# Modulated transformer block: sliding-window and differential attention, gated convolutional feed-forward

A Trainium2 kernel in Tile, and a series of changes to it. Each change is traced through the code, then its result is given.

The kernel processes 512 tokens of width 1024 through an adaptively modulated norm, two attention branches, a gated merge, a convolutional feed-forward block and a final norm. Most large products run as `mm3`: each fp32 operand is split into a high and a low F32R part by ScalarE and VectorE, and TensorE adds three products into one of eight PSUM banks, tagged `f`, `s`, `t` and `v`. For each differential head, `diff_values` squares the head's output, `stats` turns the sums into reciprocal roots, scaled by -2, stored in four columns of `cols`, `to_rows` transposes these and broadcasts them through DRAM into `rb`, and `spread` multiplies. Weight tiles stream in by DMA while `fill` advances queued matmul work and `after` delays the norm steps by a count of steps. Tile orders conflicting accesses to tiles, with `issue_after` and priorities shaping the order of issue.

## The inputs

The reference program's inputs, by name, type and shape:

~~~text
x: float32 [1, 512, 1024]
c: float32 [1, 1024]
w_ada: float32 [1, 1024, 6144]
b_ada: float32 [1, 6144]
norm1_g: float32 [1, 1024]
w_in: float32 [1, 1024, 4352]
swa_sinks: float32 [1, 8]
diff_lambda: float32 [1, 4, 64]
diff_subln_g: float32 [1, 128]
w_branch_swa: float32 [1, 512, 1024]
w_branch_diff: float32 [1, 512, 1024]
w_out: float32 [1, 1024, 1024]
norm2_g: float32 [1, 1024]
w_up: float32 [1, 1024, 5632]
conv_w: float32 [1, 3, 2816]
conv_b: float32 [1, 2816]
w_down: float32 [1, 2816, 1024]
final_g: float32 [1024]
~~~

## The kernel

This version passes the check below. Parts that the changes do not touch are left out, as marked.

~~~python
from contextlib import ExitStack
import concourse.bass as bass
import concourse.tile as tile
from concourse import mybir
from concourse.masks import make_identity
from concourse._compat import with_exitstack
F32 = mybir.dt.float32
F32R = mybir.dt.float32r
AF = mybir.ActivationFunctionType
ALU = mybir.AluOpType
PSUM = bass.MemoryType.PSUM
P = 128
D = 1024
S = 512
KT = D // P
NT = S // P
DFF = 2816
FT = DFF // P
EPS = 1e-6
NEG = -1e30
LAM_INIT = 0.2
SWA_PAIRS = 4
DIFF_HEADS = 4
WB = 3
HP = 100000
ST = 6
ADA_LATE = 180
ADA_EVERY = 5
G1_AT = 12
M5_AT = 4
STAT_LAG = (6, 6, 6, 6)
ROW_LAG = (17, 17, 16, 17)
NORM_LAG = (36, 36, 36, 26)
VA_AT = 5
SWA_FILL = (2, 1, 6, 2, 2, 2, 2, 5, 0)
DIFF_FILL = (3, 2, 4, 2)
NCOL = 161
G1COL = NCOL + 16
G2COL = NCOL + 24
TILE_QA, TILE_QD, TILE_KD, TILE_GA, TILE_GD = -2, 2, 6, 10, 18
@with_exitstack
def kernel_body(
# ... lines 43 to 46 left out
    columns: bass.AP,
    w_ada_0: bass.AP,
    w_ada_t: bass.AP,
    w_first: bass.AP,
    w_tiles: bass.AP,
# ... lines 52 to 60 left out
):
# ... lines 62 to 64 left out
    def pool(name, bufs=1, space=None, stack=ctx):
        kw = {} if space is None else {"space": space}
        return stack.enter_context(tc.tile_pool(name=name, bufs=bufs, reuse_waits="tile", **kw))
    cpool = pool("const")
    big = pool("big")
    wp = pool("w")
    ps = pool("ps", space=PSUM)
    dp = pool("rows", space=bass.MemoryType.DRAM)
    def bank(tag, bufs, shape, name, dt=F32):
        return ps.tile(shape, dt, tag=tag, bufs=bufs, name=name)
    def fbank(name):
        return bank("f", 2, [P, S], name)
    def sbank(name, shape=(P, S)):
        return bank("s", 3, list(shape), name)
    def tbank(name, shape=(P, S)):
        return bank("t", 2, list(shape), name)
    def vbank(name, shape=(P, S)):
        return bank("v", 1, list(shape), name)
    def raw_tile(shape, name):
        return wp.tile(shape, F32, tag="raw", bufs=4, name=name)
    def to_rows(dst, lo, n, name):
        turned = vbank(name, (P, P))
        nc.tensor.transpose(turned, cols[:, lo + n - P : lo + n], ident)
        part = cpool.tile([32, P], F32, tag="part", name=name + "p")
        with tc.high_priority(offset=2 * HP):
            nc.scalar.copy(part, turned[96:])
        d = dp.tile([n, P], F32, name=name + "d")
        nc.gpsimd.dma_start(d, part[32 - n :])
        nc.gpsimd.dma_start(dst, d.rearrange("k q -> (k q)").partition_broadcast(P))
    casts, lows, recent = [None], [None], [None, None]
    def split_pair(raw, shape, name):
        hi = wp.tile(shape, F32R, tag="whi", bufs=WB, name=name + "_h")
        lo = wp.tile(shape, F32R, tag="wlo", bufs=WB, name=name + "_l")
        casts[0], lows[0] = split(hi, lo, raw)
        recent[:] = recent[1:] + lows
        return hi, lo
    def split(hi, lo, src):
        return nc.scalar.copy(hi, src), nc.vector.tensor_sub(lo, src, hi.bitcast(F32))
    def mm3(o, lh, ll, rh, rl, start, stop):
        nc.tensor.matmul(o, lh, rh, start=start, stop=False)
        nc.tensor.matmul(o, lh, rl, start=False, stop=False)
        nc.tensor.matmul(o, ll, rh, start=False, stop=stop)
    ident = cpool.tile([P, P], F32, name="ident")
    make_identity(nc, ident)
    ones = cpool.tile([P, P], F32, name="ones")
    nc.gpsimd.memset(ones, 1.0)
    warm = cpool.tile([P, 1], F32, name="warm")
    nc.vector.memset(warm, 0.0)
    nc.scalar.activation(warm, warm, AF.Exp)
    hold = cpool.tile([P, 1], F32, name="hold")
    mhalf = cpool.tile([P, 4], F32, name="mhalf")
    nc.gpsimd.memset(mhalf, -0.5)
    cols = cpool.tile([P, NCOL + 64], F32, name="cols")
    nc.scalar.dma_start(cols[:, :NCOL], columns)
    ccol, bsh, bsc1 = cols[:, 0:8], cols[:, 8:16], cols[:, 16:24]
    blate, n1g, n2g = cols[:, 24:56], cols[:, 56:64], cols[:, 64:72]
    cv, sublnc = cols[:, 72:160], cols[:, 160:161]
    sink = cpool.tile([P, 8], F32, name="sink")
    lamv = cpool.tile([P, 4, 64], F32, name="lamv")
    root_in = [None]
    def rstd_start(ssq, n, d, wpool, plus=None):
        ms = wpool.tile([P, n], F32, tag="rs_a", bufs=3, name="ms")
        if plus is None:
            nc.vector.tensor_scalar(ms, ssq, 1.0 / d, EPS, ALU.mult, ALU.add)
        else:
            root_in[0] = nc.vector.scalar_tensor_tensor(ms, ssq, 1.0 / d, plus, ALU.mult, ALU.add)
        r0 = wpool.tile([P, n], F32, tag="rs_c", bufs=3, name="r0")
        nc.gpsimd.tensor_tensor(r0, ms, mhalf[:, :n], ALU.pow)
        return ms, r0
    def rstd_end(dst, ms, r0, n, wpool):
        t = wpool.tile([P, n], F32, tag="rs_b", bufs=3, name="rt")
        if n == 1:
            nc.vector.scalar_tensor_tensor(t, r0, r0, ms, ALU.mult, ALU.mult)
        else:
            nc.vector.tensor_mul(t, r0, r0)
            nc.vector.tensor_mul(t, t, ms)
        nc.vector.scalar_tensor_tensor(dst, t, -3.0, r0, ALU.add, ALU.mult)
    def root_start(ssq, d, wpool, plus):
        r0 = wpool.tile([P, 1], F32, tag="rs_c", bufs=3, name="r0")
        nc.scalar.activation(r0, ssq, AF.Sqrt, bias=plus, scale=1.0 / d)
        ms = wpool.tile([P, 1], F32, tag="rs_a", bufs=3, name="ms")
        nc.vector.scalar_tensor_tensor(ms, ssq, 1.0 / d, plus, ALU.mult, ALU.add)
        return ms, r0
    def root_end(dst, ms, r0, wpool):
        nc.vector.reciprocal(r0, r0)
        rstd_end(dst, ms, r0, 1, wpool)
    def root_table(behind):
        nc.scalar.activation(warm, behind, AF.Sqrt, scale=0.0)
    def rstd_m2(dst, ssq, n, d, wpool, plus=None):
        rstd_end(dst, *rstd_start(ssq, n, d, wpool, plus), n, wpool)
    def parts_of(n):
        a = big.tile([P, 6, S], F32R, tag=f"h{n}A", name=f"hT{n}A")
        b = big.tile([P, 2, S], F32R, tag=f"h{n}B", name=f"hT{n}B")
        return [a[:, k] for k in range(6)] + [b[:, k] for k in range(2)]
    hTh, hTl = parts_of("h"), parts_of("l")
    HALVES = (slice(0, S // 2), slice(S // 2, S))
    p1 = ExitStack()
    pp = pool("p1", stack=p1)
    xT = big.tile([P, KT // 2, 2 * S], F32, tag="qa", name="xT")
    adaw, w0, wts = {}, {}, {}
    def load_ada(k):
        if k % 4 < 2:
            adaw[k] = big.tile([P, 2, D], F32, tag=("outh", "outl")[k % 4], name=f"adaw{k}")
        else:
            adaw[k] = pp.tile([P, 2, D], F32, tag="adaw", bufs=2, name=f"adaw{k}")
        for j in (1, 0):
            if k == 0 and j == 0:
                for sl in HALVES:
                    at = slice(2 * sl.start, 2 * sl.stop)
                    nc.sync.dma_start(adaw[0][:, 0, at], w_ada_0[:, at])
            else:
                nc.sync.dma_start(adaw[k][:, j], w_ada_t[(1 - j) * D + k * P : (1 - j) * D + (k + 1) * P, :])
    def load_w0(k):
        w0[k] = raw_tile([P, D], f"w0_{k}")
        nc.sync.dma_start(w0[k], w_first[k])
    def x_of(k):
        return xT[:, k // 2, k % 2 * S : k % 2 * S + S]
    for p in range(KT // 2):
        nc.sync.dma_start(xT[:, p], x_t[p])
    load_ada(0)
    load_w0(0)
    for k in range(1, KT):
        load_ada(k)
        load_w0(k)
    nc.sync.dma_start(sink, swa_sinks[0].partition_broadcast(P))
    nc.sync.dma_start(
        lamv.rearrange("p a b -> p (a b)"), diff_lambda[0].rearrange("a b -> (a b)").partition_broadcast(P)
    )
    acc = [sbank("aka"), sbank("aqa0"), sbank("aqa1"), fbank("av0"), fbank("av1"), vbank("ava"), tbank("av2"), tbank("av3")]
    FEATURES = {0: 0, 5: 1, 1: 2, 2: 3}
    TOKENS = {3: 0, 4: 1, 6: 2, 7: 3}
    man = ExitStack()
    man.enter_context(tc.manual_schedule(engines={nc.vector.engine, nc.scalar.engine, nc.tensor.engine, nc.gpsimd.engine}))
    def keep_warm(n):
        for i in range(n):
            nc.tensor.matmul(acc[5][:, :P], ones, ones, start=True, stop=True)
    qsc = cpool.tile([P, 4], F32, name="qsc")
    for i in range(4):
        nc.gpsimd.memset(qsc[0:64, i : i + 1], 2.0 ** (i - 2))
        nc.gpsimd.memset(qsc[64:128, i : i + 1], 2.0 ** (i + 2))
    dsw = cpool.tile([P, 256], F32, name="dsw")
    nc.gpsimd.iota(dsw, [[1, 256]], base=-128, channel_multiplier=-1, allow_small_or_imprecise_dtypes=True)
    nc.gpsimd.affine_select(dsw, dsw, [[-1, 256]], ALU.is_ge, NEG, base=128, channel_multiplier=1)
    nc.gpsimd.affine_select(dsw, dsw, [[1, 256]], ALU.is_gt, NEG, base=0, channel_multiplier=-1)
    ddf = cpool.tile([P, 512], F32, name="ddf")
    nc.gpsimd.iota(ddf, [[1, 512]], base=-384, channel_multiplier=-1, allow_small_or_imprecise_dtypes=True)
    nc.gpsimd.affine_select(ddf, ddf, [[-1, 512]], ALU.is_ge, NEG, base=384, channel_multiplier=1)
    mean = cpool.tile([P, 32], F32, name="mean")
    nc.gpsimd.memset(mean, 1.0 / P)
    eps = cpool.tile([P, 1], F32, name="eps")
    nc.gpsimd.memset(eps, EPS)
    keep_warm(10)
    cs = cpool.tile([P, 8], F32, name="cs")
    nc.scalar.activation(cs, ccol, AF.Exp, scale=-1.0)
    nc.vector.tensor_scalar_add(cs, cs, 1.0)
    nc.vector.reciprocal(cs, cs)
    nc.vector.tensor_mul(cs, cs, ccol)
    csb = big.tile([P, D], F32, tag="row", name="csb")
# ... lines 223 to 230 left out
    cb = cpool.tile([P, 8], F32, name="cb")
    nc.vector.tensor_mul(cb, bsc1, n1g)
    mods = {k: pp.tile([P, 16], F32, tag="mod", bufs=3, name=f"mod{k}") for k in range(KT)}
    def mod_rows(k, j):
        a = adaw[k][:, j]
        nc.vector.tensor_tensor_reduce(a, a, csb, 1.0, 0.0, ALU.mult, ALU.add, mods[k][:, 2 + j : 3 + j])
    def mod_end(k, sums):
        m = mods[k]
        nc.scalar.activation(m[:, 0:1], sums[0], AF.Identity, bias=cb[:, k : k + 1], scale=n1g[:, k : k + 1])
        nc.scalar.activation(m[:, 1:2], sums[1], AF.Identity, bias=bsh[:, k : k + 1])
    def split_hi(k, sl=slice(0, D)):
        pl, nb = (wp, WB) if k % 2 == 0 else (pp, 2)
        if k not in wts:
            wts[k] = [pl.tile([P, D], F32R, tag=g, bufs=nb, name=f"{g}0{k}") for g in ("whi", "wlo")]
        nc.scalar.copy(wts[k][0][:, sl], w0[k][:, sl])
    def split_lo(k):
        nc.vector.tensor_sub(wts[k][1], w0[k], wts[k][0].bitcast(F32))
    NB = P
    ALL = slice(0, S)
    def head_mod(a0, a1):
        for a in range(a0, a1):
            nc.tensor.matmul(
                acc[3][:, :NB], adaw[0][:, 0, a * P : (a + 1) * P], cs[:, a : a + 1].to_broadcast([P, NB]),
                start=a == 0, stop=a == KT - 1,
            )
    stat = acc[6][:, : NT * NB].rearrange("p (t n) -> p t n", n=NB)
    def sums(p, ts=range(NT)):
        for t in ts:
            nc.tensor.matmul(
                stat[:, t], sqs[p][:, t * P : (t + 1) * P], ones[:, :NB], start=p == 0 and t == 0, stop=True,
                skip_group_check=True,
            )
    sqs = [pp.tile([P, 2 * S], F32, tag="sq", bufs=4, name=f"sq{p}") for p in range(KT // 2)]
    for p in range(KT // 2):
        for hf in range(2) if p >= 2 else (None,):
            sl = ALL if hf is None else HALVES[hf]
            sq, xx = (a.rearrange("p (a s) -> p a s", a=2)[:, :, sl] for a in (sqs[p], xT[:, p]))
            nc.scalar.activation(sq, xx, AF.Square)
            nc.vector.tensor_add(sq[:, 0], sq[:, 0], sq[:, 1])
            sums(p, range(NT) if hf is None else range(2 * hf, 2 * hf + 2))
        if p == 1:
            nc.vector.tensor_copy(csb[:, :S], acc[0])
    root_table(sqs[3][:, 0:1])
    nc.vector.tensor_copy(csb[:, S:], acc[1])
    def shift_half(hf):
        a = adaw[0][:, 1, hf * S : (hf + 1) * S]
        nc.vector.tensor_tensor_reduce(
            a, a, csb[:, hf * S : (hf + 1) * S], 1.0, 0.0, ALU.mult, ALU.add, mods[0][:, 4 + hf : 5 + hf]
        )
    shift_half(0)
    r0 = pp.tile([P, NT], F32, tag="rs_c", bufs=3, name="r0")
    nc.scalar.activation(r0, stat[:, :, 0], AF.Sqrt, bias=eps, scale=1.0 / D)
    ms = pp.tile([P, NT], F32, tag="rs_a", bufs=3, name="ms")
    nc.vector.tensor_scalar(ms, stat[:, :, 0], 1.0 / D, EPS, ALU.mult, ALU.add)
    nc.vector.reciprocal(r0, r0)
    rst = pp.tile([P, NT], F32, name="rst")
    rstd_end(rst, ms, r0, NT, pp)
    m = mods[0]
    shift_half(1)
# ... lines 290 to 297 left out
    rstb = pp.tile([P, S], F32, name="rstb")
    hfs, tiles = {}, {}
    def scale_x(k, sl=ALL):
        nc.vector.tensor_mul(x_of(k)[:, sl], x_of(k)[:, sl], (rstb if k else acc[7])[:, sl])
    def h_tile(k, which, sl=ALL):
        if k not in hfs:
            hfs[k] = pp.tile([P, S], F32, tag="hf", bufs=2, name=f"hf{k}")
        dst = (hTh[k], hfs[k])[which]
        tiles[k] = nc.scalar.activation(dst[:, sl], x_of(k)[:, sl], AF.Identity, bias=mods[k][:, 1:2], scale=mods[k][:, 0:1])
    def h_low(k):
        tiles[k, 0] = nc.vector.tensor_sub(hTl[k], hfs[k], hTh[k].bitcast(F32))
    def product(k, i, p):
        w, h = ((0, 0), (1, 0), (0, 1))[p]
        start, stop = k == 0 and p == 0, k == KT - 1 and p == 2
        ht = (hTh, hTl)[h][k]
        if i in FEATURES:
            c = FEATURES[i] * P
            nc.tensor.matmul(acc[i], wts[k][w][:, c : c + P], ht, start=start, stop=stop)
        else:
            t = TOKENS[i] * P
            nc.tensor.matmul(acc[i], ht[:, t : t + P], wts[k][w][:, S:], start=start, stop=stop)
    def mm_k(k, part):
        if k < KT - 1:
            for i in (3, 4, 6, 0, 1, 2, 5, 7) if k < 2 else range(8):
                product(k, i, part)
        elif part == 0:
            for i in (0, 3, 1, 5, 2, 4, 6, 7):
                for p in range(3):
                    product(k, i, p)
    keep_warm(3)
    scale_x(0, HALVES[0])
    scale_x(0, HALVES[1])
    for sl in HALVES:
        h_tile(0, 0, sl)
    h_tile(0, 1)
# ... lines 333 to 336 left out
    for k in range(KT):
        n = k + 1
        mm_k(k, 0)
        if n < KT:
# ... lines 341 to 343 left out
            mod_end(n, [mods[n][:, 2 + j : 3 + j] for j in range(2)])
            for sl in HALVES if n == 1 else (ALL,):
                h_tile(n, 0, sl)
            h_tile(n, 1)
# ... lines 348 to 356 left out
    va = big.tile([P, NT, P], F32, tag="kvB", name="va")
    man.close()
    p1.close()
    at = ExitStack()
    ap = pool("att", stack=at)
    qa = big.tile([P, 4, 2, S], F32R, tag="qa", name="qa")
    ka = big.tile([P, 2, 2, S], F32R, tag="kvA", name="ka")
    lower, upper = slice(0, 64), slice(64, P)
    outa = [big.tile([P, 4, S], F32R, tag=f"out{g}", name=f"outa{g}") for g in "hl"]
    def evac(hi, lo, src, scale=None):
        if scale is None:
            nc.scalar.copy(hi, src)
            nc.vector.tensor_sub(lo, src, hi.bitcast(F32))
        else:
            nc.scalar.activation(hi, src, AF.Copy, scale=scale)
            nc.vector.scalar_tensor_tensor(lo, src, scale, hi.bitcast(F32), ALU.mult, ALU.subtract)
    halves = ((lower, upper), (upper, lower))
    def stack(dst, src, scale, soon=HP, high=True, low=True):
        with tc.high_priority(offset=soon) if soon else ExitStack():
            sc = [scale if isinstance(scale, float) else scale[own] for own, _ in halves]
# ... lines 377 to 392 left out
    vv = [big.tile([P, DIFF_HEADS, S], F32R, tag=f"vv{g}", name=f"vv{g}") for g in "hl"]
    vaT = big.tile([P, S], F32, tag="sq2", name="vaT")
# ... lines 395 to 402 left out
    def load_tile(n, name):
        r = raw_tile([P, KT, P], name)
        nc.sync.dma_start(r, w_tiles[n])
        return split_pair(r, [P, KT, P], name)
# ... lines 407 to 432 left out
    def turn_va():
        pv = tbank("pva")
        for t in range(NT):
            nc.tensor.transpose(pv[:, t * P : (t + 1) * P], vaT[:, t * P : (t + 1) * P], ident)
        with tc.high_priority(offset=2 * HP):
            nc.scalar.copy(va.rearrange("p t d -> p (t d)"), pv)
    with tc.issue_after(tiles[KT - 1, 0].ins):
        nsink = cpool.tile([P, 8], F32, name="nsink")
# ... lines 441 to 445 left out
    def prefetch(most=2):
        while units and len(loaded) < most:
            load, run = units.pop(0)
            loaded.append((load(), run))
    def fill(n):
        for _ in range(n):
# ... lines 452 to 471 left out
            if tick[0] >= ADA_LATE and tick[0] % ADA_EVERY == 0:
                next(ada, None)
    def after(n, fn):
        later.append([n, fn])
    def steps(o, wts, rhs, nk, k0=0, cl=slice(0, P)):
        wh, wl = wts
        for k in range(nk):
            mm3(o, wh[:, k, cl], wl[:, k, cl], rhs[0][k0 + k], rhs[1][k0 + k], k == 0, k == nk - 1)
            if k < nk - 1:
                yield
# ... lines 482 to 484 left out
    def swa_scores(i, n0):
        if n0 == 0:
            c = pairs[i] = Pair()
            c.nm, c.lsum, c.es = (
                ap.tile([P, 2, NT], F32, tag=t, bufs=2, name=f"{t}{i}") for t in ("nm", "lsum", "es")
            )
            c.sb = [ap.tile([P, 2, P], F32, tag="st0", bufs=2, name=f"st{i}_0")]
            c.sb += [ap.tile([P, 2, 256], F32, tag="st", bufs=ST, name=f"st{i}_{n}") for n in range(1, NT)]
# ... lines 493 to 530 left out
    def swa_transpose(i, j):
        c = pairs[i]
        pt = ap.tile([P, 1024], F32, tag=("aTh", "aTl")[j], bufs=2, name=f"pT{i}_{j}")
        for b in range(2):
            wb = 512 if b == 0 else 384
            tp = tbank(f"tp{i}_{j}_{b}")
            for m in range(wb // P):
                kb, n = 2 * b + m // 2, 2 * b + m // 2 + m % 2
                off = (kb - max(0, n - 1)) * P
                nc.tensor.transpose(tp[:, m * P : (m + 1) * P], c.sb[n][:, j, off : off + P], ident)
            with tc.high_priority(offset=2 * HP):
                c.copy = c.copies[j] = nc.scalar.copy(pt[:, b * 512 : b * 512 + wb], tp[:, :wb])
        c.pT.append(pt)
    def swa_values(i):
        o = (vbank, sbank)[i % 2](f"oa{i}")
        for kb in (0, 2, 1, 3):
            w = P if kb == 3 else 2 * P
            for j in range(2):
                hd = slice(64 * j, 64 * j + 64)
                nc.tensor.matmul(
                    o[hd, kb * P : kb * P + w], va[:, kb, hd], pairs[i].pT[j][:, kb * 256 : kb * 256 + w],
                    start=kb == 0, stop=kb == 3, skip_group_check=True,
                )
        evac(outa[0][:, i], outa[1][:, i], o)
    heads = {}
    def add_q(i):
        def q(wts):
            o = fbank(f"pqa{i}")
            yield from steps(o, wts, hT, KT)
            stack(qa[:, i], o, qsc[:, i : i + 1])
        units.append((None, q))
    def add_head(h):
        def q(wts):
            t = heads[h] = ap.tile([P, 6, S], F32R, tag="qk", bufs=2, name=f"qk{h}")
            o = fbank(f"pq{h}")
            yield from steps(o, wts, hT, KT)
            stack(t[:, 0:2], o, 2.0 ** (2 * h - 1), HP if h > 1 else HP // 2)
        def k(wts):
            t = heads[h]
            o = fbank(f"pk{h}")
            yield from steps(o, wts, hT, KT)
            double(t[:, 2:6].rearrange("p (j b) s -> p j b s", b=2), o, HP if h > 1 else HP // 2)
        for run, n in ((q, TILE_QD), (k, TILE_KD)):
            units.append((lambda n=n: load_tile(n + h, f"w{n}_{h}"), run))
    AW = 384
    def diff_scores(*ss):
# ... lines 577 to 590 left out
        for s, sps, w in ops:
            h, n = divmod(s, NT)
            mx = ap.tile([P, 2], F32, tag="dmx", bufs=3, name=f"dmx{h}_{n}")
            pm = []
            for m in range(2):
                st = ap.tile([P, w], F32, tag="st", bufs=ST, name=f"sd{h}_{n}_{m}")
                with tc.high_priority(offset=HP):
                    nc.vector.tensor_tensor_reduce(
                        st, sps[m], ddf[:, 512 - w : 512], -(2.0 ** (-2 * (h + 1))), 3e38, ALU.add, ALU.min,
# ... lines 600 to 603 left out
    def diff_softmax(s):
        with tc.high_priority(offset=HP):
            h, n = divmod(s, NT)
            mx, pm = scored[s]
            if n == 0:
                sums[h] = ap.tile([P, 2, NT], F32, tag="dls", bufs=2, name=f"dls{h}")
# ... lines 610 to 619 left out
    def diff_transpose(s):
        h, n = divmod(s, NT)
        if n == 0:
            aTs[h] = [ap.tile([P, 1664], F32R, tag=g, bufs=2, name=f"{g}{h}") for g in ("aTh", "aTl")]
# ... lines 624 to 626 left out
        hi, lo = (a.rearrange("p (b q) -> p b q", q=P)[:, n : 4 * n + 1 : 3] for a in aTs[h])
        with tc.high_priority(offset=HP):
            evac(hi, lo, tp[:, : (n + 1) * P].rearrange("p (k q) -> p k q", q=P))
    emptied, summed = {}, {}
    def diff_values(h):
        aTh, aTl = aTs[h]
        o = vbank(f"od{h}")
        for k in range(NT):
            q0 = k * P
# ... lines 636 to 640 left out
        sq = big.tile([P, S], F32, tag="sq2", name=f"sq{h}")
        of = big.tile([P, S], F32, tag=("kvA", "kvB")[h % 2], name=f"of{h}")
        with tc.high_priority(offset=HP):
            nc.scalar.activation(sq, o, AF.Square)
            emptied[h] = nc.scalar.activation(of, o, AF.Copy, scale=sublnc)
        def stats():
            pss = vbank(f"pss{h}", (P, P))
            for n in range(NT):
                nc.tensor.matmul(pss[32 * n : 32 * n + 32], mean, sq[:, n * P : (n + 1) * P], start=True, stop=True)
            row = cpool.tile([P, P], F32, tag="part", name=f"row{h}")
            with tc.high_priority(offset=HP):
                summed[h] = nc.vector.tensor_copy(row, pss)
            l0, e0 = sums[h][:, 0], sums[h][:, 1]
            nc.gpsimd.tensor_tensor(e0, l0, l0, ALU.mult)
            nc.gpsimd.tensor_scalar_mul(e0, e0, EPS)
            back = dp.tile([NT, P], F32, name=f"back{h}")
            nc.gpsimd.dma_start(back, row[0:P:32])
            ms = ap.tile([P, NT], F32, tag="rs_a", bufs=3, name=f"ms{h}")
            nc.gpsimd.dma_start(ms, back.rearrange("n q -> q n"))
            rs = cols[:, NCOL + NT * h : NCOL + NT * h + NT]
            nc.gpsimd.tensor_tensor(ms, ms, e0, ALU.add)
            r0 = ap.tile([P, NT], F32, tag="rs_c", bufs=3, name="r0")
            nc.gpsimd.tensor_tensor(r0, ms, mhalf, ALU.pow)
            t = ap.tile([P, NT], F32, tag="rs_b", bufs=3, name="rt")
            nc.gpsimd.tensor_tensor(t, r0, r0, ALU.mult)
            nc.gpsimd.tensor_tensor(t, t, ms, ALU.mult)
            nc.gpsimd.tensor_scalar_add(t, t, -3.0)
            nc.gpsimd.tensor_tensor(rs, t, r0, ALU.mult)
            last = h == DIFF_HEADS - 1
            rb = big.tile([P, S], F32, tag="sq2", name="rb3") if last else ap.tile([P, S], F32, tag="rb", name=f"rb{h}")
            def spread():
                with ExitStack() as place:
                    for b in recent:
                        place.enter_context(tc.issue_after(b.ins))
                    if not last:
                        place.enter_context(tc.issue_after(summed[h + 1].ins))
                    nc.vector.tensor_mul(of, of, rb)
                with tc.high_priority(offset=HP), ExitStack() as place:
                    if not last:
                        place.enter_context(tc.issue_after(emptied[h + 1].ins))
                    split(vv[0][:, h], vv[1][:, h], of)
            after(ROW_LAG[h], lambda: to_rows(rb, NCOL + NT * h, NT, f"rs{h}"))
            after(NORM_LAG[h], spread)
        after(STAT_LAG[h], stats)
    def ada_behind(op):
        behind_dve[:] = [op]
        next(ada)
        behind_dve.clear()
    late_mod = cpool.tile([P, 32], F32, name="late_mod")
    def ada_rows():
        for idx in range(32):
            r = raw_tile([P, D], f"ra{idx}")
            nc.sync.dma_start(r, w_ada_t[2 * D + idx * P : 2 * D + (idx + 1) * P, :])
            with ExitStack() as place:
                place.enter_context(tc.high_priority(offset=HP // 2))
                for b in behind_dve or recent:
                    place.enter_context(tc.issue_after(b.ins))
                nc.vector.tensor_tensor_reduce(r, r, csb, 1.0, 0.0, ALU.mult, ALU.add, late_mod[:, idx : idx + 1])
            yield
    pair_w = {}
    def add_gate_a(j):
        def gate(wts):
            o = fbank(f"pga{j}")
            yield from steps(o, wts, hT, KT)
            with tc.high_priority(offset=HP):
                nc.scalar.activation(ta[:, j], o, AF.Tanh, scale=0.5)
        def load():
            if j % 2 == 0:
                r = raw_tile([P, 4, 2 * P], f"wba{j}")
                for a in range(2):
                    nc.sync.dma_start(
                        r[64 * a : 64 * a + 64],
                        wba[256 * a : 256 * a + 256, j * P : (j + 2) * P].rearrange("(i p) n -> p i n", p=64),
# ... lines 714 to 716 left out
        def branch(wts):
            o = fbank(f"pA{j}")
            rhs = [[outa[b][:, k] for k in range(4)] for b in range(2)]
            yield from steps(o, wts, rhs, 4, cl=slice(j % 2 * P, j % 2 * P + P))
            nc.vector.scalar_tensor_tensor(ta[:, j], ta[:, j], 1.0, o, ALU.add, ALU.mult)
        def load_gate():
            with ExitStack() if j else tc.high_priority(offset=HP):
                return load_tile(TILE_GA + j, f"wga{j}")
        units.append((load_gate, gate))
# ... lines 726 to 732 left out
    add_head(1)
    with tc.issue_after(vat_copy.ins):
        fill(SWA_FILL[0])
        swa_scores(0, 0)
        with tc.issue_after(pairs[0].last.ins):
            fill(SWA_FILL[1])
            swa_scores(0, 2)
    with tc.issue_after(pairs[0].last.ins), tc.issue_after(vat_copy.ins):
        with tc.high_priority(offset=HP):
            keep_v(6, (1,))
            keep_v(4, (1,))
# ... lines 744 to 746 left out
        lp = cpool.tile([P, 2, 64], F32, tag="part", name="lp")
        ls = cpool.tile([P, 2], F32, name="ls")
        nlam = cpool.tile([P, 1], F32, name="nlam")
# ... lines 750 to 757 left out
    for i in range(SWA_PAIRS):
# ... lines 759 to 775 left out
        fill(SWA_FILL[7 + i % 2])
    while units or loaded or current:
        fill(1)
    ta = big.tile([P, KT, S], F32, tag="qa", name="ta")
# ... lines 780 to 783 left out
    diff_softmax(1)
    with tc.issue_after(pairs[SWA_PAIRS - 1].copy.ins):
        fill(DIFF_FILL[0])
    for s in range(4 * DIFF_HEADS):
        h, n = divmod(s, NT)
        if n == 3 and h < 2:
            waiting = units[:]
            units.clear()
# ... lines 792 to 817 left out
    def gpart(i, shape, name, dt=F32):
        if i < 2:
            return big.tile(shape, dt, tag=("vvh", "vvl")[i], name=name)
        return bp.tile(shape, dt, tag=f"gT{i}", name=name)
    mg = [[bp.tile([P, 2, S], F32R, tag="gx", bufs=5, name=f"mg{i}{b}") for b in "hl"] for i in range(2)]
    mg += [[bp.tile([P, 2, S], F32R, tag="gx", bufs=5, name="mg2h"), bp.tile([P, 2, S], F32R, tag="y", name="mg2l")]]
    mg += [[bp.tile([P, 2, S], F32R, tag="fgb", name="mg3h"), gpart(5, [P, 2, S], "mg3l", F32R)]]
# ... lines 825 to 833 left out
    def add_gate_d(j):
        def gate(wts):
            o = fbank(f"pgd{j}")
            yield from steps(o, wts, hT, KT)
            tds[j] = tdall[:, j % 3]
            nc.scalar.activation(tds[j], o, AF.Tanh, scale=0.5)
        units.append((lambda: load_tile(TILE_GD + j, f"wgd{j}"), gate))
    def add_merge(j):
        def load():
            if j % 2 == 0:
                r = raw_tile([P, 4, 2 * P], f"wbd{j}")
                nc.sync.dma_start(r, wbd[:, j * P : (j + 2) * P].rearrange("(i p) n -> p i n", p=P))
                if j % 4:
                    wb = bp.tile([P, 2, 4, 2 * P], F32R, tag="m5w", name=f"wbd{j}")
# ... lines 848 to 876 left out
    def brow(dst, src):
        nc.gpsimd.dma_start(dst, src.partition_broadcast(P))
    TAIL = 3
# ... lines 880 to 884 left out
    g2row = big.tile([P, D], F32, tag="row", name="g2row")
# ... lines 886 to 888 left out
    x1 = big.tile([P, NT, D], F32, tag="qa", name="x1")
    for t in range(NT):
        nc.sync.dma_start(x1[:, t], xd[t * P : (t + 1) * P, :])
    def eight(name):
        return [
            [tbank(name + "0"), tbank(name + "1")],
            [fbank(name + "2"), fbank(name + "3")],
            [sbank(name + "4"), sbank(name + "5")],
            [sbank(name + "6"), vbank(name + "7")],
        ]
    def load_rows(src, k, name, gate):
        r = raw_tile([P, D], name)
        nc.sync.dma_start(r, src[k * P : (k + 1) * P, :])
        nc.vector.tensor_mul(r, r, gate)
        return split_pair(r, [P, D], name)
    def tok_proj(acc, lh, ll, wts, nk, done, half_done=None):
        def step(k, t, hfs=(0, 1)):
            wh, wl = wts[k]
# ... lines 907 to 925 left out
    bh = big.tile([P, 3, 4, 256], F32R, tag="hhA", name="bh")
    bl = big.tile([P, 3, 4, 256], F32R, tag="hlA", name="bl")
# ... lines 928 to 936 left out
    def add_and_stat(acc, dst, x, wpool, name):
        ss = []
        for hf in range(2):
            sl = slice(hf * S, (hf + 1) * S)
            nc.vector.tensor_add(dst[:, sl], x[:, sl], acc[hf])
            sq = wpool.tile([P, S], F32, tag="sq2", bufs=1, name=f"sq{name}{hf}")
            s1 = wpool.tile([P, 1], F32, tag="ss2", bufs=8, name=f"ss{name}{hf}")
# ... lines 944 to 947 left out
        rs = wpool.tile([P, 1], F32, tag="rs2", bufs=4, name=f"rs{name}")
        rstd_m2(rs, ss[1], 1, D, wpool, plus=ss[0])
        return rs
    NPR, H = FT // 2, S // 2
    upw = wup.rearrange("(h a p) n -> p h a n", h=2, a=4)
    def upblock(J, m, h):
        c0 = m * DFF + 2 * J * P
        return upw[:, h, :, c0 : c0 + 2 * P]
    early_w = [
        big.tile([P, 2, 4, 256], F32R, tag=g, name=f"early{i}") for i, g in enumerate(("kvA", "kvB", "outh", "outl"))
    ]
    W, R = {}, {}
    def load_raw(dst, blocks):
        nc.sync.dma_start(dst, upblock(*blocks[0]))
        for blk in blocks[1:]:
            nc.gpsimd.dma_start(dst, upblock(*blk), accum_op=ALU.add)
        return dst
    def gx4(name):
        return bp.tile([P, 4, 256], F32, tag="gx", bufs=5, name=name)
    def load_a(J, h):
        R[J, "a1%d" % (h + 1)] = load_raw(raw_tile([P, 4, 256], f"wa{J}_{h}"), [(J, 0, h)])
    def load_s1(J):
        R[J, "s1"] = load_raw(gx4(f"s1_{J}"), [(J, 1, 0), (J, 1, 1)])
    def load_s3(J):
        R[J, "s3"] = load_raw(gx4(f"s3_{J}"), [(J, 1, 0), (J, 0, 0)])
    def load_a22(J):
        R[J, "a22"] = load_raw(gx4(f"a22_{J}"), [(J, 1, 1)])
    SRC = dict(p1="a11", m5="s1", m6="s1", p2="a12", m7="s3", p3="s1", p4="a22")
    def sum_w(J, name):
        src = R[J, SRC[name]]
        nc.vector.tensor_add(src, src, R[J, "a11" if name == "m6" else "a12"])
    def cast_w(J, name):
        W[J, name] = [
            wp.tile([P, 4, 256], F32R, tag=g, bufs=WB, name=f"{name}_{J}_{g}") for g in ("whi", "wlo")
        ]
        nc.scalar.copy(W[J, name][0], R[J, SRC[name]])
    def low_w(J, name):
        hi, lo = W[J, name]
        nc.vector.tensor_sub(lo, R[J, SRC[name]], hi.bitcast(F32))
    def prep(J, name, dst=None):
        if dst is not None:
            W[J, name] = dst
# ... lines 990 to 1009 left out
    m5w = bp.tile([P, 2, 4, 256], F32R, tag="m5w", name="m5w")
# ... lines 1011 to 1014 left out
    tt = [
        big.tile([P, 2, 4, 256], F32R, tag=g, name=f"t{i + 1}") for i, g in enumerate(("kvA", "kvB", "outh", "outl"))
    ]
    b11, b21 = (big.tile([P, 4, 256], F32, tag=f"h{g}B", name=f"braw{n}") for g, n in (("h", "11"), ("l", "21")))
# ... lines 1019 to 1022 left out
    T = dict(
# ... lines 1024 to 1048 left out
    def conv_bias(J, u):
        j = 2 * J + u
        nc.scalar.activation(grow(j), av[J][:, u], AF.Identity, bias=cv[:, 66 + j : 67 + j], scale=cv[:, 44 + j : 45 + j])
    def conv_taps(J, u):
        j, a, cc = 2 * J + u, av[J][:, u], grow(2 * J + u)
        nc.vector.scalar_tensor_tensor(cc[:, 1:], a[:, : S - 1], cv[:, 22 + j : 23 + j], cc[:, 1:], ALU.mult, ALU.add)
        nc.vector.scalar_tensor_tensor(cc[:, 2:], a[:, : S - 2], cv[:, j : j + 1], cc[:, 2:], ALU.mult, ALU.add)
    def conv_gelu(J, u):
        nc.scalar.activation(grow(2 * J + u), grow(2 * J + u), AF.Gelu)
    def conv(J, u):
        conv_bias(J, u)
        conv_taps(J, u)
        conv_gelu(J, u)
    def behind(J, name):
        o = [] if name == "c22" else psum(J, name)
        g2 = g22[:, J % 2] if name in ("m5", "m7", "c22") else None
        if name == "p1":
            av[J] = big.tile([P, 2, S], F32, tag=("hhB", "hlB")[J % 2], name=f"a{J}")
# ... lines 1067 to 1099 left out
    def add_x(t, hf):
        sl = slice(hf * S, (hf + 1) * S)
        nc.vector.tensor_add(x1[:, t, sl], x1[:, t, sl], oacc[t][hf])
    def square2(t, hfs=(0, 1)):
        for hf in hfs:
            sq = big.tile([P, S], F32, tag="sq2", name=f"sqo{t}{hf}")
            ssq[t, hf] = bp.tile([P, 1], F32, tag="ss2", bufs=8, name=f"sso{t}{hf}")
            nc.scalar.activation(sq, x1[:, t, hf * S : (hf + 1) * S], AF.Square, accum_out=ssq[t, hf])
            if hf == 0:
                nc.vector.tensor_scalar(ssq[t, 0], ssq[t, 0], 1.0 / D, EPS, ALU.mult, ALU.add)
    def norm_a(t):
        r2[t] = root_start(ssq[t, 1], D, bp, ssq[t, 0])
    def norm_b(t):
        rs = bp.tile([P, 1], F32, tag="rs2", bufs=4, name=f"rso{t}")
        root_end(rs, *r2[t], bp)
        xns[t] = xnp[t // 2][:, t % 2]
        return rs
    def norm_c(t, rs):
        nc.vector.tensor_scalar_mul(xns[t], x1[:, t], rs)
    def norm_halves(t, rs):
        nc.vector.tensor_scalar_mul(xns[t][:, :S], x1[:, t, :S], rs)
        nc.scalar.activation(xns[t][:, S:], x1[:, t, S:], AF.Copy, scale=rs)
# ... lines 1122 to 1129 left out
    def mod_one(dst, tp, g, kk, on_vector=False):
        k = 2 * g + kk
        if on_vector:
            nc.vector.tensor_scalar(dst[:, kk], tp[:, kk], a2c[:, k : k + 1], s2c[:, k : k + 1], ALU.mult, ALU.add)
        else:
            nc.scalar.activation(dst[:, kk], tp[:, kk], AF.Identity, bias=s2c[:, k : k + 1], scale=a2c[:, k : k + 1])
    def ks(g):
        return slice(2 * (g % 2), 2 * (g % 2) + 2)
    def early(g, part):
        src = (b11, b21)[g // 2][:, ks(g)]
        hi, lo = bh[:, g // 2, ks(g)], bl[:, g // 2, ks(g)]
# ... lines 1141 to 1148 left out
    def hi_t(i, src, q=slice(0, 4)):
        nc.scalar.copy(tt[i][:, 0, q], src[:, q])
    def lo_t(i, src, q=slice(0, 4)):
        nc.vector.tensor_sub(tt[i][:, 1, q], src[:, q], tt[i][:, 0, q].bitcast(F32))
# ... lines 1153 to 1159 left out
    def hi_early(i):
        nc.scalar.copy(W[1, f"p{i}"][0], R[1, f"a1{i}"])
    def lo_early(i, q):
        hi, lo = W[1, f"p{i}"]
        V.tensor_sub(lo[:, q], R[1, f"a1{i}"][:, q], hi[:, q].bitcast(F32))
# ... lines 1165 to 1231 left out
    def grow(j):
        return gT[j // 4][:, j % 4]
    fgb = bp.tile([P, D], F32, tag="fgb", name="fgbr")
    pairs2 = bp.tile([P, 2 * S], F32, tag="y", name="pairs2")
# ... lines 1236 to 1383 left out
    cbuf = [big.tile([P, 2048], F32, tag=g, name=f"chain_{g}") for g in ("kvA", "kvB", "outh", "outl")]
# ... lines 1385 to 1388 left out
    s2 = big.tile([P, NPR, H], F32, tag="hhA", name="s2")
    s4 = big.tile([P, NPR, H], F32, tag="hlA", name="s4")
    second = {g: big.tile([P, 2, S], F32, tag=t, name=f"b22_{g}") for g, t in enumerate(("hhB", "hlB"))}
# ... lines 1392 to 1394 left out
    def wblock(g, a, hf):
        return wd4[:, grp[g][0] : grp[g][1], a, hf * S : (hf + 1) * S]
    def ablock(g, a, hf):
        return gT4[g][:, :, a, hf * H : (hf + 1) * H]
    def streamed(g):
        r = raw_tile([P, grp[g][1] - grp[g][0], S], f"b21_{g}")
        nc.sync.dma_start(r, wblock(g, 1, 0))
        return r
    def seconds(g):
        if g not in second:
            second[g] = raw_tile([P, grp[g][1] - grp[g][0], S], f"b22_{g}")
        nc.sync.dma_start(second[g], wblock(g, 1, 1))
        return second[g]
    def thirds(g):
        return second[g]
    for g in range(len(grp)):
        nc.sync.dma_start(chain[g], wblock(g, 0, 0))
    def chained(g):
        return chain[g]
    def add_s2(g):
        nc.vector.tensor_add(s2[:, grp[g][0] : grp[g][1]], ablock(g, 0, 1), ablock(g, 0, 0))
    def add_s4(g):
        sl = slice(*grp[g])
        nc.vector.tensor_sub(s4[:, sl], s2[:, sl], ablock(g, 1, 0))
    def add_s3(g):
        nc.vector.tensor_sub(ablock(g, 0, 1), s2[:, slice(*grp[g])], ablock(g, 1, 1))
# ... lines 1421 to 1431 left out
    def square(t, hf):
        sq = big.tile([P, S], F32, tag="sq2", name=f"sqd{t}{hf}")
        s1 = bp.tile([P, 1], F32, tag="ss2", bufs=8, name=f"ssd{t}{hf}")
        nc.scalar.activation(sq, x1[:, t, hf * S : (hf + 1) * S], AF.Square, accum_out=s1)
        parts[t, hf] = s1
    def stat_start(t):
        a, b = parts[t, 0], parts[t, 1]
        nc.vector.tensor_scalar(a, a, 1.0 / D, EPS, ALU.mult, ALU.add)
        parts[t] = root_start(b, D, bp, a)
    def stat_end(t):
        rs = bp.tile([P, 1], F32, tag="rs2", bufs=4, name=f"rsd{t}")
        root_end(rs, *parts[t], bp)
        return rs
    def res(t, hf):
        return x1[:, t, hf * S : (hf + 1) * S]
    def gate(hf):
        return g2b[hf]
    def after_pass(name):
        V = nc.vector
# ... lines 1451 to 1463 left out
        elif name == "m7":
# ... lines 1465 to 1469 left out
                def add(u=u):
                    V.tensor_add(res(2 + u, 1), res(2 + u, 1), e2[:, u])
                    square(2 + u, 1)
                yield add
            for u in two:
                def gain(u=u):
                    stat_start(u)
                    V.tensor_mul(e2[:, u], res(2 + u, 1), fgb[:, S:])
                yield gain
            for u in two:
                def row(u=u):
                    nc.scalar.activation(x1[:, u], x1[:, u], AF.Copy, scale=stat_end(u))
                    nc.sync.dma_start(od[u * P : (u + 1) * P, :], x1[:, u])
# ... lines 1483 to 1489 left out
                def add(u=u):
                    V.tensor_add(res(u, 1), res(u, 1), e[:, u])
                    square(u, 1)
# ... lines 1493 to 1499 left out
                def add(u=u):
                    V.tensor_add(res(u, 0), res(u, 0), m1[:, u])
                    square(u, 0)
# ... lines 1503 to 1505 left out
    def last_mul(u, src, sl=slice(0, S)):
        nc.vector.tensor_mul(m1[:, u, sl], src[:, sl], gate(0)[:, sl])
    def last_add(u, sl=slice(0, S)):
        nc.vector.tensor_add(res(2 + u, 0)[:, sl], res(2 + u, 0)[:, sl], m1[:, u, sl])
    def last_square(u, sl=slice(0, S)):
        sq = big.tile([P, S], F32, tag="sq2", name=f"sqe{u}_{sl.start}")
        s1 = bp.tile([P, 1], F32, tag="ss2", bufs=8, name=f"sse{u}_{sl.start}")
        nc.scalar.activation(sq[:, sl], res(2 + u, 0)[:, sl], AF.Square, accum_out=s1)
        return s1
    def partial(s1, plus=EPS):
        nc.vector.tensor_scalar(s1, s1, 1.0 / D, plus, ALU.mult, ALU.add)
        return s1
    def last_final(u, rs, sl=slice(0, S)):
        nc.vector.scalar_tensor_tensor(
            res(2 + u, 0)[:, sl], res(2 + u, 0)[:, sl], rs, fgb[:, :S][:, sl], ALU.mult, ALU.mult
        )
        nc.sync.dma_start(od[(2 + u) * P : (3 + u) * P, :S][:, sl], res(2 + u, 0)[:, sl])
    def last_scale2(u, rs, q, sl=slice(0, S)):
        nc.scalar.activation(res(2 + u, 1)[:, sl], e2[:, u, sl], AF.Copy, scale=rs)
        q.dma_start(od[(2 + u) * P : (3 + u) * P, S:][:, sl], res(2 + u, 1)[:, sl])
    def last_rows(todo):
# ... lines 1527 to 1544 left out
        rs0 = bp.tile([P, 1], F32, tag="rs2", bufs=4, name="rse0")
# ... lines 1546 to 1554 left out
        rs1 = bp.tile([P, 1], F32, tag="rs2", bufs=4, name="rse1")
# ... lines 1556 to 1561 left out
    def prepare(i, g):
# ... lines 1563 to 1565 left out
        wh = wp.tile([P, n, S], F32R, tag="whi", bufs=WB, name=f"{name}wh{g}")
        wl = wp.tile([P, n, S], F32R, tag="wlo", bufs=WB, name=f"{name}wl{g}")
        ax = bp.tile([P, 2, n, H], F32R, tag="gx", bufs=5, name=f"{name}a{g}")
# ... lines 1569 to 1575 left out
        ops[i, g] = ah, al, wh, wl
    def multiply(i, g, u, sl=slice(0, S), o=None, fresh=False):
        name, bank2 = passes[i][:2]
        ah, al, wh, wl = ops[i, g]
# ... lines 1580 to 1589 left out
    NG = len(grp)
    HOLD = 3
    EACH = {3: (0, 2, 2, 2, 1, 1), 4: (0, 0, 1, 1, 2, 2), 5: (0, 0, 2, 2, 2, 2), 6: (0, 0, 2, 2, 3, 3)}
# ... lines 1593 to 1611 left out
_INS = [
# ... lines 1613 to 1615 left out
_OUTS = [((1, 512, 1024), "float32")]
def kernel(**inputs):
# ... lines 1618 to 1639 left out
    for name in _INS:
        a = _np.ascontiguousarray(laid[name])
        arrays[f"in_{name}_dram"] = a
        args.append(nc.dram_tensor(f"in_{name}_dram", a.shape, mybir.dt.from_np(a.dtype), kind="ExternalInput").ap())
    for i, (shape, dtype) in enumerate(_OUTS):
        dt = mybir.dt.from_np(_np.dtype(dtype))
        args.append(nc.dram_tensor(f"out_{i}_dram", shape, dt, kind="ExternalOutput").ap())
# ... lines 1647 to 1651 left out
~~~

## The check

Each version is built for the chip and then run in the instruction-level simulator with its race detector on. The run must end, and the outputs must be finite and agree with the reference within bounds. A version can fail by a data race (a PSUM bank conflict among them), a semaphore race, a deadlock, NaN or inf, wrong values, a read of memory that it has not written, or a refusal by the build. The simulator fills memory that was never written with NaN and refuses most reads of bytes that still belong to an earlier tile. Tile gives a tile its slot at its first write; tiles of one tag take their slots in the order in which the code first writes them, while other ready work may be reordered; a deadlock over slots is found when the kernel is built.

## Change 1, to the kernel above

~~~diff
--- before.py
+++ after.py
@@ -29,8 +29,8 @@
 G1_AT = 12
 M5_AT = 4
 STAT_LAG = (6, 6, 6, 6)
-ROW_LAG = (17, 17, 16, 17)
-NORM_LAG = (36, 36, 36, 26)
+ROW_LAG = (8, 8, 6, 7)
+NORM_LAG = (34, 34, 34, 24)
 VA_AT = 5
 SWA_FILL = (2, 1, 6, 2, 2, 2, 2, 5, 0)
 DIFF_FILL = (3, 2, 4, 2)
@@ -209,8 +209,6 @@
     ddf = cpool.tile([P, 512], F32, name="ddf")
     nc.gpsimd.iota(ddf, [[1, 512]], base=-384, channel_multiplier=-1, allow_small_or_imprecise_dtypes=True)
     nc.gpsimd.affine_select(ddf, ddf, [[-1, 512]], ALU.is_ge, NEG, base=384, channel_multiplier=1)
-    mean = cpool.tile([P, 32], F32, name="mean")
-    nc.gpsimd.memset(mean, 1.0 / P)
     eps = cpool.tile([P, 1], F32, name="eps")
     nc.gpsimd.memset(eps, EPS)
     keep_warm(10)
@@ -261,8 +259,9 @@
                 skip_group_check=True,
             )
     sqs = [pp.tile([P, 2 * S], F32, tag="sq", bufs=4, name=f"sq{p}") for p in range(KT // 2)]
+    HALVES = (slice(0, S // 2), slice(S // 2, S))
     for p in range(KT // 2):
-        for hf in range(2) if p >= 2 else (None,):
+        for hf in range(2) if p == 3 else (None,):
             sl = ALL if hf is None else HALVES[hf]
             sq, xx = (a.rearrange("p (a s) -> p a s", a=2)[:, :, sl] for a in (sqs[p], xT[:, p]))
             nc.scalar.activation(sq, xx, AF.Square)
@@ -644,28 +643,21 @@
             nc.scalar.activation(sq, o, AF.Square)
             emptied[h] = nc.scalar.activation(of, o, AF.Copy, scale=sublnc)
         def stats():
-            pss = vbank(f"pss{h}", (P, P))
+            pss = vbank(f"pss{h}", (P, NT))
             for n in range(NT):
-                nc.tensor.matmul(pss[32 * n : 32 * n + 32], mean, sq[:, n * P : (n + 1) * P], start=True, stop=True)
-            row = cpool.tile([P, P], F32, tag="part", name=f"row{h}")
-            with tc.high_priority(offset=HP):
-                summed[h] = nc.vector.tensor_copy(row, pss)
+                nc.tensor.matmul(pss[:, n : n + 1], sq[:, n * P : (n + 1) * P], ones[:, 0:1], start=True, stop=True)
+            rs = cols[:, NCOL + NT * h : NCOL + NT * h + NT]
             l0, e0 = sums[h][:, 0], sums[h][:, 1]
             nc.gpsimd.tensor_tensor(e0, l0, l0, ALU.mult)
             nc.gpsimd.tensor_scalar_mul(e0, e0, EPS)
-            back = dp.tile([NT, P], F32, name=f"back{h}")
-            nc.gpsimd.dma_start(back, row[0:P:32])
-            ms = ap.tile([P, NT], F32, tag="rs_a", bufs=3, name=f"ms{h}")
-            nc.gpsimd.dma_start(ms, back.rearrange("n q -> q n"))
-            rs = cols[:, NCOL + NT * h : NCOL + NT * h + NT]
-            nc.gpsimd.tensor_tensor(ms, ms, e0, ALU.add)
-            r0 = ap.tile([P, NT], F32, tag="rs_c", bufs=3, name="r0")
-            nc.gpsimd.tensor_tensor(r0, ms, mhalf, ALU.pow)
-            t = ap.tile([P, NT], F32, tag="rs_b", bufs=3, name="rt")
-            nc.gpsimd.tensor_tensor(t, r0, r0, ALU.mult)
-            nc.gpsimd.tensor_tensor(t, t, ms, ALU.mult)
-            nc.gpsimd.tensor_scalar_add(t, t, -3.0)
-            nc.gpsimd.tensor_tensor(rs, t, r0, ALU.mult)
+            with tc.high_priority(offset=HP):
+                ms, r0 = rstd_start(pss, NT, P, ap, plus=e0)
+                summed[h] = root_in[0]
+                t = ap.tile([P, NT], F32, tag="rs_b", bufs=3, name="rt")
+                nc.gpsimd.tensor_tensor(t, r0, r0, ALU.mult)
+                nc.gpsimd.tensor_tensor(t, t, ms, ALU.mult)
+                nc.gpsimd.tensor_scalar_add(t, t, -3.0)
+                nc.gpsimd.tensor_tensor(rs, t, r0, ALU.mult)
             last = h == DIFF_HEADS - 1
             rb = big.tile([P, S], F32, tag="sq2", name="rb3") if last else ap.tile([P, S], F32, tag="rb", name=f"rb{h}")
             def spread():
~~~

Each head's `stats` now sums squares into one column of `pss` per token tile and replaces its DRAM round trip with `rstd_start` on `pss`; the change also shortens `ROW_LAG` and `NORM_LAG` and squares `sqs[2]` whole. Two things are to be checked: whether the four `start=True` matmuls leave every `pss` column complete for `rstd_start`, and whether `summed[h + 1]` is set when `spread` of head `h` looks it up.

`pss` is now `vbank(f"pss{h}", (P, NT))`, and step `n` writes only `pss[:, n : n + 1]`, from `sq[:, n * P : (n + 1) * P]` and `ones[:, 0:1]`. The contraction over 128 partitions ends in that one matmul. The Trainium skill's PSUM page states that a matmul with the first flag clears status bits over the bank and leaves the data it does not write. Step 1 therefore cannot harm column 0, and no column needs a second add. `rstd_start` reads all four columns, so Tile makes it wait for all four matmuls. It scales by 1/128, the value `mean` held, and adds `e0`.

With `plus=e0`, `rstd_start` stores its VectorE instruction in `root_in[0]`, and the next line puts it in `summed[h]`. `STAT_LAG` is 6 for every head, so `stats` of head `h + 1` follows by one head's distance. The fills give at most 28 steps from `stats` of one head to `stats` of the next, against 34 in `NORM_LAG`, which counts from `stats` of head `h`. Head 3 skips the lookup through `last`. The key is there for heads 0 to 2. `rb` has one slot for heads 0 to 2, and a `to_rows` that comes early waits there for the earlier `spread`, which needs nothing from a later `rb`.

Verdict: it passes the check.

Result: the version passed the check.

## Change 2, to the kernel above

~~~diff
--- before.py
+++ after.py
@@ -29,8 +29,8 @@
 G1_AT = 12
 M5_AT = 4
 STAT_LAG = (6, 6, 6, 6)
-ROW_LAG = (17, 17, 16, 17)
-NORM_LAG = (36, 36, 36, 26)
+ROW_LAG = (8, 8, 6, 7)
+NORM_LAG = (34, 34, 34, 24)
 VA_AT = 5
 SWA_FILL = (2, 1, 6, 2, 2, 2, 2, 5, 0)
 DIFF_FILL = (3, 2, 4, 2)
@@ -157,7 +157,6 @@
         b = big.tile([P, 2, S], F32R, tag=f"h{n}B", name=f"hT{n}B")
         return [a[:, k] for k in range(6)] + [b[:, k] for k in range(2)]
     hTh, hTl = parts_of("h"), parts_of("l")
-    HALVES = (slice(0, S // 2), slice(S // 2, S))
     p1 = ExitStack()
     pp = pool("p1", stack=p1)
     xT = big.tile([P, KT // 2, 2 * S], F32, tag="qa", name="xT")
@@ -168,12 +167,8 @@
         else:
             adaw[k] = pp.tile([P, 2, D], F32, tag="adaw", bufs=2, name=f"adaw{k}")
         for j in (1, 0):
-            if k == 0 and j == 0:
-                for sl in HALVES:
-                    at = slice(2 * sl.start, 2 * sl.stop)
-                    nc.sync.dma_start(adaw[0][:, 0, at], w_ada_0[:, at])
-            else:
-                nc.sync.dma_start(adaw[k][:, j], w_ada_t[(1 - j) * D + k * P : (1 - j) * D + (k + 1) * P, :])
+            src = w_ada_t[(1 - j) * D + k * P : (1 - j) * D + (k + 1) * P, :] if k or j else w_ada_0
+            nc.sync.dma_start(adaw[k][:, j], src)
     def load_w0(k):
         w0[k] = raw_tile([P, D], f"w0_{k}")
         nc.sync.dma_start(w0[k], w_first[k])
@@ -209,8 +204,6 @@
     ddf = cpool.tile([P, 512], F32, name="ddf")
     nc.gpsimd.iota(ddf, [[1, 512]], base=-384, channel_multiplier=-1, allow_small_or_imprecise_dtypes=True)
     nc.gpsimd.affine_select(ddf, ddf, [[-1, 512]], ALU.is_ge, NEG, base=384, channel_multiplier=1)
-    mean = cpool.tile([P, 32], F32, name="mean")
-    nc.gpsimd.memset(mean, 1.0 / P)
     eps = cpool.tile([P, 1], F32, name="eps")
     nc.gpsimd.memset(eps, EPS)
     keep_warm(10)
@@ -261,8 +254,9 @@
                 skip_group_check=True,
             )
     sqs = [pp.tile([P, 2 * S], F32, tag="sq", bufs=4, name=f"sq{p}") for p in range(KT // 2)]
+    HALVES = (slice(0, S // 2), slice(S // 2, S))
     for p in range(KT // 2):
-        for hf in range(2) if p >= 2 else (None,):
+        for hf in range(2) if p == 3 else (None,):
             sl = ALL if hf is None else HALVES[hf]
             sq, xx = (a.rearrange("p (a s) -> p a s", a=2)[:, :, sl] for a in (sqs[p], xT[:, p]))
             nc.scalar.activation(sq, xx, AF.Square)
@@ -646,26 +640,31 @@
         def stats():
             pss = vbank(f"pss{h}", (P, P))
             for n in range(NT):
-                nc.tensor.matmul(pss[32 * n : 32 * n + 32], mean, sq[:, n * P : (n + 1) * P], start=True, stop=True)
-            row = cpool.tile([P, P], F32, tag="part", name=f"row{h}")
+                nc.tensor.matmul(
+                    pss[32 * n : 32 * n + 32], ones[:, :32], sq[:, n * P : (n + 1) * P], start=True, stop=True,
+                )
+            row = cpool.tile([P, P], F32, tag="part", name=f"ssrow{h}")
             with tc.high_priority(offset=HP):
                 summed[h] = nc.vector.tensor_copy(row, pss)
+            back = dp.tile([NT, P], F32, name=f"back{h}")
+            for n in range(NT):
+                nc.gpsimd.dma_start(back[n : n + 1], row[32 * n : 32 * n + 1])
+            ssq = ap.tile([P, NT], F32, tag="rs_a", bufs=3, name=f"ssq{h}")
+            nc.gpsimd.dma_start(ssq, back.rearrange("n q -> q n"))
             l0, e0 = sums[h][:, 0], sums[h][:, 1]
             nc.gpsimd.tensor_tensor(e0, l0, l0, ALU.mult)
-            nc.gpsimd.tensor_scalar_mul(e0, e0, EPS)
-            back = dp.tile([NT, P], F32, name=f"back{h}")
-            nc.gpsimd.dma_start(back, row[0:P:32])
-            ms = ap.tile([P, NT], F32, tag="rs_a", bufs=3, name=f"ms{h}")
-            nc.gpsimd.dma_start(ms, back.rearrange("n q -> q n"))
-            rs = cols[:, NCOL + NT * h : NCOL + NT * h + NT]
-            nc.gpsimd.tensor_tensor(ms, ms, e0, ALU.add)
+            nc.gpsimd.tensor_scalar_mul(e0, e0, EPS * P)
+            nc.gpsimd.tensor_tensor(ssq, ssq, e0, ALU.add)
+            nc.gpsimd.tensor_scalar_mul(ssq, ssq, 1.0 / P)
             r0 = ap.tile([P, NT], F32, tag="rs_c", bufs=3, name="r0")
-            nc.gpsimd.tensor_tensor(r0, ms, mhalf, ALU.pow)
+            nc.gpsimd.tensor_tensor(r0, ssq, mhalf, ALU.pow)
             t = ap.tile([P, NT], F32, tag="rs_b", bufs=3, name="rt")
             nc.gpsimd.tensor_tensor(t, r0, r0, ALU.mult)
-            nc.gpsimd.tensor_tensor(t, t, ms, ALU.mult)
+            nc.gpsimd.tensor_tensor(t, t, ssq, ALU.mult)
             nc.gpsimd.tensor_scalar_add(t, t, -3.0)
-            nc.gpsimd.tensor_tensor(rs, t, r0, ALU.mult)
+            nc.gpsimd.tensor_tensor(t, t, r0, ALU.mult)
+            d = dp.tile([NT, P], F32, name=f"rs{h}d")
+            nc.gpsimd.dma_start(d.rearrange("n q -> q n"), t)
             last = h == DIFF_HEADS - 1
             rb = big.tile([P, S], F32, tag="sq2", name="rb3") if last else ap.tile([P, S], F32, tag="rb", name=f"rb{h}")
             def spread():
~~~

`stats` sums with `ones`, rescales later, and sends its final `t` to a DRAM tile `d`; `mean` goes, the lags shorten, `adaw[0][:, 0]` loads in one DMA, and `HALVES` is defined later. Two things are to be checked: whether `HALVES` is bound before every use, and whether the `cols` range that `to_rows` transposes for each head holds that head's reciprocal roots.

`load_ada` now picks `src` with a condition and no longer names `HALVES`. The one definition stands after `sqs`, ahead of the squaring loop that indexes `HALVES[hf]` and of the printed `scale_x` and `h_tile` uses. Every printed use finds it bound.

`to_rows(rb, NCOL + NT * h, NT, f"rs{h}")` has `lo` 161 and `n` 4 for head 0, so it transposes `cols[:, 37:165]`. The `columns` DMA fills `cols[:, :NCOL]`, which ends at column 160. Columns 161 to 164 were written by `nc.gpsimd.tensor_tensor(rs, t, r0, ALU.mult)`, and that line and `rs` are gone. The last product now goes back into `t` and out to the `d` of `stats`, which no printed line reads.

The four columns are thus never written and hold NaN. In `turned`, the tile named `rs0`, column 37 + r becomes row r, so they fill rows 124 to 127. `nc.scalar.copy(part, turned[96:])` reads 32 rows, the last four all NaN. Those are exactly the rows that `part[32 - n :]` sends on to `rb`. A chip would use whatever bytes those columns hold as roots, which is wrong too.

Verdict: it produces NaN or inf.

Result: the version produced NaN or inf.

~~~text
NonfiniteError: rs0_1674 has 512 nan elements, 12.5%
~~~

## Change 3, on top of change 1

~~~diff
--- before.py
+++ after.py
@@ -157,7 +157,6 @@
         b = big.tile([P, 2, S], F32R, tag=f"h{n}B", name=f"hT{n}B")
         return [a[:, k] for k in range(6)] + [b[:, k] for k in range(2)]
     hTh, hTl = parts_of("h"), parts_of("l")
-    HALVES = (slice(0, S // 2), slice(S // 2, S))
     p1 = ExitStack()
     pp = pool("p1", stack=p1)
     xT = big.tile([P, KT // 2, 2 * S], F32, tag="qa", name="xT")
@@ -168,12 +167,8 @@
         else:
             adaw[k] = pp.tile([P, 2, D], F32, tag="adaw", bufs=2, name=f"adaw{k}")
         for j in (1, 0):
-            if k == 0 and j == 0:
-                for sl in HALVES:
-                    at = slice(2 * sl.start, 2 * sl.stop)
-                    nc.sync.dma_start(adaw[0][:, 0, at], w_ada_0[:, at])
-            else:
-                nc.sync.dma_start(adaw[k][:, j], w_ada_t[(1 - j) * D + k * P : (1 - j) * D + (k + 1) * P, :])
+            src = w_ada_t[(1 - j) * D + k * P : (1 - j) * D + (k + 1) * P, :] if k or j else w_ada_0
+            nc.sync.dma_start(adaw[k][:, j], src)
     def load_w0(k):
         w0[k] = raw_tile([P, D], f"w0_{k}")
         nc.sync.dma_start(w0[k], w_first[k])
@@ -209,6 +204,8 @@
     ddf = cpool.tile([P, 512], F32, name="ddf")
     nc.gpsimd.iota(ddf, [[1, 512]], base=-384, channel_multiplier=-1, allow_small_or_imprecise_dtypes=True)
     nc.gpsimd.affine_select(ddf, ddf, [[-1, 512]], ALU.is_ge, NEG, base=384, channel_multiplier=1)
+    mean = cpool.tile([P, 32], F32, name="mean")
+    nc.gpsimd.memset(mean, 1.0 / P)
     eps = cpool.tile([P, 1], F32, name="eps")
     nc.gpsimd.memset(eps, EPS)
     keep_warm(10)
~~~

The early definition of `HALVES` is removed, `load_ada` fetches `adaw[0][:, 0]` from `w_ada_0` in one DMA instead of two, and the constant tile `mean` is created again. Two things are to be checked: whether `HALVES` is bound before every remaining use, and whether the single DMA fills all of `adaw[0][:, 0]` before `head_mod` reads it.

`load_ada` no longer names `HALVES`; it selects `src` by `if k or j else w_ada_0`. The remaining definition stands after `sqs`, one line ahead of the loop whose `HALVES[hf]` serves `p == 3`. The other printed uses, `scale_x(0, HALVES[0])`, `scale_x(0, HALVES[1])` and the `for sl in HALVES` loops around `h_tile`, come later still. No printed use precedes the binding.

For `k` 0 and `j` 0 the source is all of `w_ada_0` and the destination is `adaw[0][:, 0]`, 128 partitions by 1024 columns. The two DMAs of the version it starts from covered 0:512 and 512:1024, so the single one writes the same elements. `head_mod` reads `adaw[0][:, 0, a * P : (a + 1) * P]` for `a` 0 to 7, eight blocks of 128 inside those 1024 columns. Tile makes the matmuls wait on the DMA's semaphore, and the Trainium skill's DMA page states that the full 16 increments mean all data has landed.

`mean` is a separate 32-column tile of `cpool`. `stats` sums with `ones`, so the new memset feeds no printed reader and alters no operand.

Verdict: it passes the check.

Result: the version passed the check.

## Change 4, on top of change 3

~~~diff
--- before.py
+++ after.py
@@ -204,10 +204,9 @@
     ddf = cpool.tile([P, 512], F32, name="ddf")
     nc.gpsimd.iota(ddf, [[1, 512]], base=-384, channel_multiplier=-1, allow_small_or_imprecise_dtypes=True)
     nc.gpsimd.affine_select(ddf, ddf, [[-1, 512]], ALU.is_ge, NEG, base=384, channel_multiplier=1)
-    mean = cpool.tile([P, 32], F32, name="mean")
-    nc.gpsimd.memset(mean, 1.0 / P)
     eps = cpool.tile([P, 1], F32, name="eps")
     nc.gpsimd.memset(eps, EPS)
+    nc.gpsimd.memset(cols[:, NCOL:G1COL], 0.0)
     keep_warm(10)
     cs = cpool.tile([P, 8], F32, name="cs")
     nc.scalar.activation(cs, ccol, AF.Exp, scale=-1.0)
@@ -640,21 +639,32 @@
             nc.scalar.activation(sq, o, AF.Square)
             emptied[h] = nc.scalar.activation(of, o, AF.Copy, scale=sublnc)
         def stats():
-            pss = vbank(f"pss{h}", (P, NT))
+            pss = vbank(f"pss{h}", (P, P))
             for n in range(NT):
-                nc.tensor.matmul(pss[:, n : n + 1], sq[:, n * P : (n + 1) * P], ones[:, 0:1], start=True, stop=True)
-            rs = cols[:, NCOL + NT * h : NCOL + NT * h + NT]
+                nc.tensor.matmul(
+                    pss[32 * n : 32 * n + 32], ones[:, :32], sq[:, n * P : (n + 1) * P], start=True, stop=True,
+                )
+            row = cpool.tile([P, P], F32, tag="part", name=f"ssrow{h}")
+            with tc.high_priority(offset=HP):
+                summed[h] = nc.vector.tensor_copy(row, pss)
+            back = dp.tile([NT, P], F32, name=f"back{h}")
+            nc.gpsimd.dma_start(back, row[0:P:32])
+            ssq = ap.tile([P, NT], F32, tag="rs_a", bufs=3, name=f"ssq{h}")
+            nc.gpsimd.dma_start(ssq, back.rearrange("n q -> q n"))
             l0, e0 = sums[h][:, 0], sums[h][:, 1]
             nc.gpsimd.tensor_tensor(e0, l0, l0, ALU.mult)
-            nc.gpsimd.tensor_scalar_mul(e0, e0, EPS)
-            with tc.high_priority(offset=HP):
-                ms, r0 = rstd_start(pss, NT, P, ap, plus=e0)
-                summed[h] = root_in[0]
-                t = ap.tile([P, NT], F32, tag="rs_b", bufs=3, name="rt")
-                nc.gpsimd.tensor_tensor(t, r0, r0, ALU.mult)
-                nc.gpsimd.tensor_tensor(t, t, ms, ALU.mult)
-                nc.gpsimd.tensor_scalar_add(t, t, -3.0)
-                nc.gpsimd.tensor_tensor(rs, t, r0, ALU.mult)
+            nc.gpsimd.tensor_scalar_mul(e0, e0, EPS * P)
+            nc.gpsimd.tensor_tensor(ssq, ssq, e0, ALU.add)
+            nc.gpsimd.tensor_scalar_mul(ssq, ssq, 1.0 / P)
+            r0 = ap.tile([P, NT], F32, tag="rs_c", bufs=3, name="r0")
+            nc.gpsimd.tensor_tensor(r0, ssq, mhalf, ALU.pow)
+            t = ap.tile([P, NT], F32, tag="rs_b", bufs=3, name="rt")
+            nc.gpsimd.tensor_tensor(t, r0, r0, ALU.mult)
+            nc.gpsimd.tensor_tensor(t, t, ssq, ALU.mult)
+            nc.gpsimd.tensor_scalar_add(t, t, -3.0)
+            nc.gpsimd.tensor_tensor(t, t, r0, ALU.mult)
+            d = dp.tile([NT, P], F32, name=f"rs{h}d")
+            nc.gpsimd.dma_start(d.rearrange("n q -> q n"), t)
             last = h == DIFF_HEADS - 1
             rb = big.tile([P, S], F32, tag="sq2", name="rb3") if last else ap.tile([P, S], F32, tag="rb", name=f"rb{h}")
             def spread():
~~~

`mean` is replaced by a zero memset of `cols[:, NCOL:G1COL]`, and `stats` returns to row sums passed through DRAM, with its final `t` sent to a DRAM tile `d`. Two things are to be checked: whether `row` gets the single `part` slot without a circular wait against `to_rows`, and whether the `cols` range that `to_rows` transposes holds each head's reciprocal roots.

The tag `part` has one slot, since `cpool` has `bufs=1`. `row` is filled by `nc.vector.tensor_copy(row, pss)` and read only by the DMA into `back`. The `part` of `to_rows` is filled from `turned` and read only by the DMA into its own DRAM tile. Both functions take the `v` bank first and the `part` slot second, so the two tags are taken in one order. Neither outgoing DMA needs a later `part` tile, so each holder drains and no circle forms.

`nc.gpsimd.memset(cols[:, NCOL:G1COL], 0.0)` writes columns 161 to 176. The `rs` slice and its final product are gone from `stats`; the result stays in `t` and goes to the `d` of `stats`, which no printed line reads. `to_rows` for head `h` still takes its last four rows from columns 161 + 4`h` to 164 + 4`h`, which hold the zeros.

`rb` is therefore zero for all 512 tokens, and `nc.vector.tensor_mul(of, of, rb)` clears the head. `split` writes zeros to `vv[0][:, h]` and `vv[1][:, h]` for all four heads. Everything stays finite, but the differential attention's normalised output is lost.

Verdict: it gives wrong values.

Result: the version gave wrong values.

~~~text
output 0 (1, 512, 1024): relative error 1.257e+00 (under 2e-2 is asked for); farthest at (0, 73, 148): -170.95831298828125 for 121.85438537597656
~~~
